# A change to a kernel

A Trainium2 kernel in raw Bass. Each change is traced through the code before it is run; then its result is given, and at the end why.

## The inputs

From the reference program:

~~~python
D_MODEL = 1024
BATCH = 1
SEQ = 256
DEPTH = 2
GRID_W = 64
N_META = 16
HEAD_DIM = 64
N_Q_HEADS = D_MODEL // HEAD_DIM
N_KV_HEADS = 4
GROUP = N_Q_HEADS // N_KV_HEADS
QKV_WIDTH = (N_Q_HEADS + 2 * N_KV_HEADS) * HEAD_DIM
Q_BLOCK = 128
ROPE_AXIS = HEAD_DIM // 2
ROPE_THETA = 10000.0
D_RNN = D_MODEL
N_RG_BLOCKS = 4
RG_BW = D_RNN // N_RG_BLOCKS
CONV_W = 4
CONV_LEFT = 2
RG_C = 8.0
D_FF = 2816
N_ATTN = (DEPTH + 1) // 2
N_REC = DEPTH // 2
NORM_EPS = 1e-6
kernel_name = "hybrid_gqa_rglru_macaron_encoder"
_drawn_inputs = setup_inputs
def setup_inputs(seed: int = 0) -> dict:
    key = jax.random.key(seed)
    ks = jax.random.split(key, 20)
    nrm = lambda k, shape, fan_in: jax.random.normal(k, shape, jnp.float32) * (fan_in ** -0.5)
    a0 = jax.random.uniform(ks[14], (N_REC, 2, D_RNN), jnp.float32, 0.9, 0.999)
    return {
        "x": jax.random.normal(ks[0], (BATCH, SEQ, D_MODEL), jnp.float32),
        "meta_tokens": jax.random.normal(ks[1], (N_META, D_MODEL), jnp.float32),
        "norm_gains": 1.0 + 0.05 * jax.random.normal(ks[2], (DEPTH, 6, D_MODEL), jnp.float32),
        "ffn_w_in": nrm(ks[3], (DEPTH, 2, D_MODEL, 2 * D_FF), D_MODEL),
        "ffn_w_out": nrm(ks[4], (DEPTH, 2, D_FF, D_MODEL), D_FF),
        "attn_w_qkv": nrm(ks[5], (N_ATTN, D_MODEL, QKV_WIDTH), D_MODEL),
        "attn_q_gain": 1.0 + 0.05 * jax.random.normal(ks[6], (N_ATTN, HEAD_DIM), jnp.float32),
        "attn_k_gain": 1.0 + 0.05 * jax.random.normal(ks[7], (N_ATTN, HEAD_DIM), jnp.float32),
        "attn_w_o": nrm(ks[8], (N_ATTN, N_Q_HEADS * HEAD_DIM, D_MODEL), N_Q_HEADS * HEAD_DIM),
        "rec_w_in": nrm(ks[9], (N_REC, D_MODEL, 2 * D_RNN), D_MODEL),
        "rec_conv_w": nrm(ks[10], (N_REC, CONV_W, D_RNN), CONV_W),
        "rec_conv_b": 0.01 * jax.random.normal(ks[11], (N_REC, D_RNN), jnp.float32),
        "rec_gate_w": nrm(ks[12], (N_REC, 2, 2, N_RG_BLOCKS, RG_BW, RG_BW), RG_BW),
        "rec_gate_b": 0.01 * jax.random.normal(ks[13], (N_REC, 2, 2, D_RNN), jnp.float32),
        "rec_lambda": jnp.log(a0) - jnp.log1p(-a0),
        "rec_w_out": nrm(ks[15], (N_REC, D_RNN, D_MODEL), D_RNN),
    }
def setup_inputs(seed=0):
    import zlib
    import numpy as np
    out = dict(_drawn_inputs(seed))
    spreads = {}
    factors = {'rec_conv_b': 4.296, 'rec_gate_b': 34.252}
    for name, (base, spread) in spreads.items():
        noise = np.random.default_rng([zlib.crc32(name.encode()), seed]).standard_normal(out[name].shape)
        drawn = base * np.exp(spread * noise) if base else spread * noise
        out[name] = __import__('jax').numpy.asarray(drawn.astype(out[name].dtype))
    for name, factor in factors.items():
        out[name] = (out[name] * factor).astype(out[name].dtype)
    return out
~~~

## The kernel

This version passes the check below. Parts that the changes do not touch are left out, as marked.

~~~python
from contextlib import ExitStack
import numpy as np
import concourse.bass as bass
from concourse import mybir
ALU = mybir.AluOpType
ACT = mybir.ActivationFunctionType
F32 = mybir.dt.float32
F32R = mybir.dt.float32r
AX_X = mybir.AxisListType.X
P = 128
D = 1024
KC = D // P
SEQ = 256
META = 16
L = SEQ + META
FF = 2816
FC = FF // P
HD = 64
NKV = 4
# ... lines 20 to 28 left out
EPS = 1e-6
WEIGHT_SLOTS = 4
UNIT_TILES = 16
OUT_K = (6, 6, 5, 5)
TOK = [(0, P), (P, P), (2 * P, L - 2 * P)]
KT = 96
KTOK = [0, KT, L - KT]
OVERLAP = 2 * KT - KTOK[2]
FFN_IN_UNITS = FC
FFN_OUT_UNITS = 4 * len(OUT_K)
FFN_UNITS = FFN_IN_UNITS + FFN_OUT_UNITS
U_QKV = FFN_UNITS
U_WO = U_QKV + 6
U_FFN = [0, U_WO + 4, U_WO + 4 + FFN_UNITS, 0]
U_REC = U_FFN[2] + FFN_UNITS
# ... lines 44 to 50 stand in the diff
C_ID, C_ONES, C_BONES, C_ROT, C_COS, C_SIN = 0, P, P + 1, P + 3, 2 * P + 3, 2 * P + 3 + L
C_N = 2 * P + 3 + 2 * L
NPROJ = 6
TILES_S = 9
def shape_constants():
    c = np.zeros((P, C_N), np.float32)
    c[:, C_ID:C_ID + P] = np.eye(P)
    half = HD // 2
    for m in range(P):
        if m % HD < half:
# ... lines 61 to 77 left out
def build(nc, x, meta, gains, ffn_in, ffn_out, w_qkv, q_gain, k_gain, w_o, rec_in, conv_w, conv_b,
          gate_w, gate_b, lam, rec_out, consts, out):
    ctx = ExitStack()
    with ctx:
        def sb(name, shape, dt=F32):
            return ctx.enter_context(nc.sbuf_tensor(name, shape, dt))
        def sem(name):
            return ctx.enter_context(nc.semaphore(name))
        h = sb("h", [P, KC, L])
        xh, xl = sb("xh", [P, KC, L], F32R), sb("xl", [P, KC, L], F32R)
        raw = sb("raw", [P, WEIGHT_SLOTS, UNIT_TILES * P])
        wh = sb("wh", [P, WEIGHT_SLOTS, UNIT_TILES * P], F32R)
        wl = sb("wl", [P, WEIGHT_SLOTS, UNIT_TILES * P], F32R)
        mg = sb("mg", [P, KC, L])
        cst = sb("cst", [P, C_N])
        vec_a = sb("vec_a", [P, 96])
        vec_h = sb("vec_h", [P, 96])
        vec_b = sb("vec_b", [P, VB])
        tmp = sb("tmp", [P, 8, L])
        pad = sb("pad", [P, 2, L + 4])
        sqb = sb("sqb", [P, 2, L])
        sqh = sb("sqh", [P, 2, L])
        acc = sb("acc", [P, L])
        hacc = sb("hacc", [P, L])
        r = sb("r", [P, L])
# ... lines 103 to 108 stand in the diff
        c4 = sb("c4", [P, 2, KC])
        c8 = sb("c8", [P, 2, KC])
        qg = sb("qg", [P, 2])
        nmax = sb("nmax", [P, NKV * TILES_S])
        rsum = sb("rsum", [P, NKV * TILES_S])
        rinv = sb("rinv", [P, NKV * TILES_S])
# ... lines 115 to 122 stand in the diff
            pass
        with nc.sbuf_tensor("xch", [P, 2, 2, L], F32R) as xch, nc.sbuf_tensor("xcl", [P, 2, 2, L], F32R) as xcl, \
                nc.sbuf_tensor("xc", [P, 2, 2, L], F32) as xc, nc.sbuf_tensor("gr", [P, 2, 2, 2, L], F32) as gr, \
                nc.sbuf_tensor("gi", [P, 2, 2, 2, L], F32) as gi, nc.sbuf_tensor("gw", [P, 2, 2, 2, L], F32) as gw, \
                nc.sbuf_tensor("gm", [P, 2, 2, 2, L], F32) as gm:
            pass
        ctx.enter_context(nc.sbuf_tensor("region", [P, 2 * FC * L], F32))
        bank = [ctx.enter_context(nc.psum_tensor(f"bank{i}", [P, 512], F32)) for i in range(8)]
# ... lines 131 to 133 left out
        S_BANK = (bank[0], bank[1], bank[6], bank[7])
        ident = cst[:, C_ID:C_ID + P]
        rotm = cst[:, C_ROT:C_ROT + P]
        head_mean_w = cst[:, C_BONES:C_BONES + 2]
        mean_w = cst[:, C_ONES:C_ONES + 1]
        cos = cst[:, C_COS:C_COS + L]
        sin = cst[:, C_SIN:C_SIN + L]
# ... lines 141 to 146 stand in the diff
        s_xin = sem("tokens_landed")
        landed = [sem(f"landed{i}") for i in range(WEIGHT_SLOTS)]
        wh_ready, w_ready, out_unit_used = sem("wh_ready"), sem("w_ready"), sem("out_unit_used")
        vecs_t, x_trans = sem("vecs_transposed"), sem("x_transposed")
        lam_a, lam_v = sem("lambda_act"), sem("lambda_dve")
        h_ready, xh_ready, x_ready = sem("h_ready"), sem("xh_ready"), sem("x_ready")
        hsq_ready, hacc_step, pre_sum, pre_root, rc_ready, r_spread, r_ready = (sem(n) for n in (
            "hsq_ready", "hacc_step", "pre_sum", "pre_root", "rc_ready", "r_spread", "r_ready"))
        gu_done, gate_scaled, silu_done, up_scaled, a_full, ah_ready, a_ready = (sem(n) for n in (
            "gu_done", "gate_scaled", "silu_done", "up_scaled", "a_full", "ah_ready", "a_ready"))
        proj_done, sq_ready, mg_ready, acc_step, post_sum, post_root, rt_ready, rt_spread, mg_scaled = (sem(n) for n in (
            "proj_done", "sq_ready", "mg_ready", "acc_step", "post_sum", "post_root", "rt_ready", "rt_spread", "mg_scaled"))
        qk_done, q_squared, q_gained, q_sum, q_step, q_root, q_rot, q_cos, q_sin, q_roped, q_spread, q_final = (sem(n) for n in (
            "qk_done", "q_squared", "q_gained", "q_sum", "q_step", "q_root", "q_rot", "q_cos", "q_sin", "q_roped", "q_spread", "q_final"))
        v_done, rsq_ready, v_ready, k_dup = (sem(n) for n in ("v_done", "rsq_ready", "v_ready", "k_dup"))
        s_done, nmax_ready, p_exp, p_inv, p_norm, t_done, pt_ready, pv_done, oh_ready, o_ready = (sem(n) for n in (
            "s_done", "nmax_ready", "p_exp", "p_inv", "p_norm", "t_done", "pt_ready", "pv_done", "oh_ready", "o_ready"))
        xr_done, pad_zero, xr_scaled, conv_step, xch_ready, xcl_ready = (sem(n) for n in (
            "xr_done", "pad_zero", "xr_scaled", "conv_step", "xch_ready", "xcl_ready"))
        g_done, sig_done, exp_done, tanh_done, rec_step, root_done, ix_done, b_done, scan_done, ysum_done = (sem(n) for n in (
# ... lines 167 to 174 stand in the diff
        for u in range(UNITS):
            gates = U_REC <= u < U_ROUT and REC_ORDER[u - U_REC][0] == "g"
            count[u % WEIGHT_SLOTS] += 64 if gates else 16
            landed_at.append(count[u % WEIGHT_SLOTS])
        def slot(u):
            return u % WEIGHT_SLOTS
        def y_part(high, c):
            if c < 4:
                return (xch if high else xcl)[:, c // 2, c % 2, :]
            return (xh if high else xl)[:, c, :]
        FFN_OF_PROJ = {0: 0, 2: 1, 3: 2, 5: 3}
        X_OF_FFN = (0, 2, 3, 5)
        PRE_GAIN = [(0, 0), (0, 2), (0, 4), (1, 0), (1, 2), (1, 4)]
        POST_GAIN = [(0, 1), (0, 3), (0, 5), (1, 1), (1, 3), (1, 5)]
        PROJ_BANKS = {n: ((4, 5), (0, 1), (0, 1), (2, 3)) if n in FFN_OF_PROJ else ((0, 1), (2, 3), (4, 5), (0, 1)) for n in range(NPROJ)}
# ... lines 190 to 195 stand in the diff
            if t == 0:
                return pt[:, j % 2, :, :, 2 * P:L], src.rearrange("p (c g q) -> p c g q", c=3, g=GROUP)[:, :, :, 16:32]
            g, half = divmod(t - 1, 2)
            return pt[:, j % 2, :, g, P * half:P * half + P], src.rearrange("p (c q) -> p c q", c=3)
# ... lines 200 to 206 left out
        def _(sp):
            def load(u, it, kn, src):
                if u >= WEIGHT_SLOTS:
                    sp.wait_ge(w_ready, u - WEIGHT_SLOTS + 1 + WEIGHT_SLOTS * it)
                dst = raw[:, slot(u), 0:kn * 256].rearrange("p (k c) -> p k c", k=kn)
                sp.dma_start(dst, src).then_inc(landed[slot(u)], 16)
            def ffn(n):
                u0 = U_FFN[n]
                vin = ffn_in[n // 2, n % 2].rearrange("(k p) c -> p k c", p=P)
                vout = ffn_out[n // 2, n % 2].rearrange("(k p) c -> p k c", p=P)
                def pair(u, it, col):
                    load(u, it, KC, vin[:, :, bass.ds(col, 256)])
                    load(u + 1, it, KC, vin[:, :, bass.ds(col + FF, 256)])
                pair(u0, 0, 0)
                pair(u0 + 2, 0, 256)
                if n == 0:
                    vectors()
                with sp.Fori(0, 4) as it:
# ... lines 225 to 235 stand in the diff
                sp.dma_start(vrow[V_GATEB:V_LAM, 1, :], gate_b.rearrange("d g (c p) -> (d g c) p", p=P)).then_inc(s_vec, 16)
                sp.dma_start(vrow[V_LAM:V_QG, 1, :], lam.rearrange("d (c p) -> (d c) p", p=P)).then_inc(s_vec, 16)
                for row, gain in ((V_QG, q_gain), (V_KG, k_gain)):
                    sp.dma_start(vrow[row:row + 1, 1, :].rearrange("a (n p) -> a n p", n=2),
                                 gain.rearrange("(a b p) -> a b p", a=1, b=1).broadcast_to([1, 2, HD])).then_inc(s_vec, 16)
                sp.dma_start(cst[:, C_ROT:C_N], consts[:, C_ROT:C_N]).then_inc(s_rope, 16)
            sp.dma_start(tok_in[META:P, 0, :], x[0:P - META, :]).then_inc(s_xin, 16)
            sp.dma_start(tok_in[:, 1, :], x[P - META:2 * P - META, :]).then_inc(s_xin, 16)
            sp.dma_start(vrow[:, 0, :], gains.rearrange("l i (c p) -> (l i c) p", p=P)).then_inc(s_in, 16)
# ... lines 245 to 254 left out
            for j, what in enumerate(REC_ORDER):
                n, u = int(what[1]), U_REC + j
                if what[0] == "g":
                    sp.wait_ge(w_ready, u - WEIGHT_SLOTS + 1)
                    dst = raw[:, slot(u), :].rearrange("p (g k c) -> p g k c", g=4, k=2)
                    for g in range(4):
                        sp.dma_start(dst[:, g], gate_w[g // 2, g % 2, n].rearrange("(k p) c -> p k c", p=P)).then_inc(landed[slot(u)], 16)
                else:
                    c0 = (D if what[0] == "x" else 0) + 256 * n
                    load(u, 0, KC, v[:, :, c0:c0 + 256])
            v = rec_out.rearrange("(k p) c -> p k c", p=P)
# ... lines 266 to 276 stand in the diff
            def product(dst, u, tile, mh, ml, first, last):
                a = wh[:, slot(u), tile * P:(tile + 1) * P]
                b = wl[:, slot(u), tile * P:(tile + 1) * P]
                pe.matmul(dst, b, mh, start=first, stop=False)
                pe.matmul(dst, a, ml, start=False, stop=False)
                return pe.matmul(dst, a, mh, start=False, stop=last)
            def keep_warm(products, dst):
                for _ in range(products):
                    pe.matmul(dst[:, 0:P], ident, ident, start=True, stop=True)
# ... lines 286 to 309 left out
            def ffn(n):
                u0, f0, x0, t0, pj = U_FFN[n], n * FC, X_OF_FFN[n] * KC, FFN_T0[n], X_OF_FFN[n]
                tiles = [[(bank[ffn_banks(m)[part]][:, t0:L], u0 + part, m) for m in range(2)] for part in range(2)]
                for step in ([tiles[0] + tiles[1]] if n else tiles):
                    pe.wait_ge(w_ready, step[-1][1] + 1)
# ... lines 315 to 319 left out
                if n == 0:
                    pe.wait_ge(s_vec, 16 * 6)
                    pe.transpose(bank[6][:, 0:VB], vrow[0:VB, 1, :], ident[0:VB, 0:VB]).then_inc(vecs_t, 1)
                def mtile(u, it, m, banks, f, before):
                    if before is not None:
                        pe.wait_ge(up_scaled, before + 1 + WEIGHT_SLOTS * it)
                    for part in range(2):
                        if m == 0:
                            pe.wait_ge(w_ready, u + 1 + part + WEIGHT_SLOTS * it)
                        for k in range(KC):
                            last = product(bank[banks[part]][:, t0:L], u + part, 2 * k + m,
                                           xh[:, k, t0:L], xl[:, k, t0:L], k == 0, k == KC - 1)
                            if f == f0 + 2 and part == 0 and k == 3:
                                spread_r(X_OF_FFN[n])
                    last.then_inc(gu_done, 1)
                def pair(p, it):
                    for j in range(2):
                        m = 2 * p + j
# ... lines 338 to 349 stand in the diff
                    for j, kn in enumerate(OUT_K):
                        pe.wait_ge(w_ready, v0 + 4 * g + j + 1 + WEIGHT_SLOTS * it)
                        for m in range(2):
                            if check and j == 0:
                                pe.wait_ge(mg_ready, 8 * pj + 2 * g + m - 1 + 2 * it)
                            for k in range(kn):
                                if g == 0 and m == 0:
                                    pe.wait_ge(a_ready, f0 + k0 + k + 1)
# ... lines 358 to 384 left out
            def projection(pj, u0, ready, step, part):
                t0 = PROJ_T0[pj]
                for g in range(4):
                    pe.wait_ge(w_ready, u0 + g + 1)
                    order = [(k, m) for k in range(KC) for m in range(2)] if g == 0 else [(k, m) for m in range(2) for k in range(KC)]
                    for k, m in order:
# ... lines 391 to 395 left out
                            pe.wait_ge(ready, k // step + 1)
                        last = product(bank[PROJ_BANKS[pj][g][m]][:, t0:L], u0 + g, 2 * k + m,
                                       part(True, k)[:, t0:L], part(False, k)[:, t0:L], k == 0, k == KC - 1)
# ... lines 399 to 404 stand in the diff
                    pe.wait_ge(x_ready, KC + k + 1)
                    for m in range(KT_N):
                        last = product(bank[m][:, 0:L], U_QKV, 2 * k + m, xh[:, k, :], xl[:, k, :], k == 0, k == KC - 1)
                        if k == KC - 1:
                            last.then_inc(qk_done, 1)
                    for c, a in enumerate(KTOK):
                        dst = bank[2 + c][0:KT, 0:NKV * HD]
                        wv_h = wh[:, slot(U_QKV + 1), k * 256:(k + 1) * 256]
                        wv_l = wl[:, slot(U_QKV + 1), k * 256:(k + 1) * 256]
# ... lines 414 to 436 left out
                for t in range(KT_N, QKT):
                    if t % 2 == 0:
                        pe.wait_ge(w_ready, U_QKV + 2 + (t - KT_N) // 2 + 1)
# ... lines 440 to 452 left out
                def scores(a):
                    j, t = divmod(a, TILES_S)
                    dst = S_BANK[a % 4]
# ... lines 456 to 463 left out
                    else:
                        g, half = divmod(t - 1, 2)
# ... lines 466 to 478 left out
                def weigh(j, g):
                    a, pair = j * TILES_S + 2 * g + 2, 2 * j + g // 2
# ... lines 481 to 514 left out
            def recurrent():
# ... lines 516 to 524 left out
                for j, what in enumerate(REC_ORDER[2:], 2):
# ... lines 526 to 528 left out
                    pe.wait_ge(w_ready, u + 1)
# ... lines 530 to 539 left out
                    else:
# ... lines 541 to 544 left out
                        for m in range(2):
# ... lines 546 to 550 left out
                            last.then_inc(xr_done if x_part else e_done, 1)
            pe.wait_ge(s_in, 16 * 2)
            pe.transpose(bank[4][:, 0:96], vrow[:, 0, :], ident[0:96, 0:96]).then_inc(vecs_t, 1)
            pe.wait_ge(s_xin, 64)
            for c in range(KC):
                if c >= 4:
                    pe.wait_ge(h_ready, c - 3)
# ... lines 558 to 565 left out
            projection(1, U_WO, o_ready, 1, lambda high, c: (xh if high else xl)[:, c, :])
            ffn(1)
            ffn(2)
            recurrent()
            pe.wait_ge(sig_done, 8 * NB)
# ... lines 571 to 583 stand in the diff
                act.wait_ge(landed[slot(u)], landed_at[u] + 16 * it)
                if freed is not None:
                    act.wait_ge(*freed)
                act.activation(wh[:, slot(u), 0:kn * 256], raw[:, slot(u), 0:kn * 256], ACT.Copy).then_inc(wh_ready, 1)
            def x_high(n, c):
                t0 = PROJ_T0[n - 1] if n else 0
                g = GAIN(*PRE_GAIN[n], c)
                act.wait_ge(h_ready, 8 * n + c + 1)
                act.activation(xh[:, c, t0:L], h[:, c, t0:L], ACT.Copy, scale=vec_a[:, g:g + 1]).then_inc(xh_ready, 1)
            def h_square(n, c):
# ... lines 594 to 596 left out
                act.activation(sqh[:, c % 2, t0:L], h[:, c, t0:L], ACT.Square).then_inc(hsq_ready, 1)
# ... lines 598 to 601 left out
            def root_of_h(n):
                act.wait_ge(pre_sum, n + 1)
                act.activation(rc_pre[:, :], SUM_PRE[0:KT, SC:SC + 3], ACT.Sqrt, bias=EPS).then_inc(pre_root, 1)
            def square_tile(pj, m, b, it=0):
# ... lines 606 to 610 left out
                act.activation(sqb[:, m % 2, t0:L], bank[b][:, t0:L], ACT.Square).then_inc(sq_ready, 1)
                if isinstance(it, int):
                    act.activation(mg[:, m, t0:L], bank[b][:, t0:L], ACT.Copy, scale=gains_of[:, g:g + 1]).then_inc(mg_ready, 1)
                else:
                    act.activation(mg[:, bass.ds(2 * it + m, 1), t0:L].rearrange("p a l -> p (a l)"), bank[b][:, t0:L],
                                   ACT.Copy, scale=gains_of[:, bass.ds(2 * it + g, 1)]).then_inc(mg_ready, 1)
            def root_of_projection(pj):
                act.wait_ge(post_sum, pj + 1)
                act.activation(rc_post[:, :], SUM_POST[0:KT, SC:SC + 3], ACT.Sqrt, bias=EPS).then_inc(post_root, 1)
            loads = [0]
            def load_table(func):
                if loads[0]:
                    act.wait_ge(table_loaded, loads[0])
                loads[0] += 1
                act.activation(warm[:, 1:2], warm[:, 0:1], func).then_inc(table_loaded, 1)
            def lambda_exponents():
# ... lines 627 to 629 left out
                act.activation(small[:, 1, :], small[:, 0, :], ACT.Exp, scale=-1.0).then_inc(lam_a, 1)
            def ffn(n, after):
                u0, f0, t0, pj = U_FFN[n], n * FC, FFN_T0[n], X_OF_FFN[n]
                def silu(m, it=0):
                    b = m % 2
                    act.wait_ge(gate_scaled, f0 + m + 1 + 4 * it)
                    if f0 + m >= 2:
                        act.wait_ge(a_full, f0 + m - 1 + 4 * it)
                    act.activation(sl[:, b, t0:L], gp[:, b, t0:L], ACT.Silu).then_inc(silu_done, 1)
                def hidden_high(m, it=0):
                    b = m % 2
                    act.wait_ge(a_full, f0 + m + 1 + 4 * it)
                    act.activation(ah[:, m, t0:L] if isinstance(it, int) else
                                   ah[:, bass.ds(4 * it + m, 1), t0:L].rearrange("p a l -> p (a l)"),
                                   aa[:, b, t0:L], ACT.Copy).then_inc(ah_ready, 1)
                def pair(p, it=0):
                    for m in (2 * p, 2 * p + 1):
                        silu(m, it)
# ... lines 648 to 654 stand in the diff
                silu(0)
                silu(1)
                high(u0 + 5, 0)
# ... lines 658 to 669 stand in the diff
                        next_unit(g, j, it, (out_unit_used, used))
                    square_tile(pj, 2 * g, PROJ_BANKS[pj][g][0], it)
                    square_tile(pj, 2 * g + 1, PROJ_BANKS[pj][g][1], it)
                    if g < 3:
                        next_unit(g, 3, it, None)
                def next_unit(g, j, it, freed):
                    if g < 3:
                        high(u0 + FFN_IN_UNITS + 4 * g + j + 4, it, OUT_K[j], freed)
                    elif after:
                        high(u0 + FFN_UNITS + j, 0, KC, freed)
                if n == 0:
                    lambda_exponents()
                load_table(ACT.Sqrt)
                group(0)
                with act.Fori(0, 2) as it:
# ... lines 685 to 690 stand in the diff
                    square_tile(pj, 2 * g + 1, PROJ_BANKS[pj][g][1])
                    if g < 3:
                        high(u0 + g + 4, 0)
                root_of_projection(pj)
            def attention():
                def squared(t):
# ... lines 697 to 699 left out
                    act.activation(qs[:, t % 2, :], bank[t % 2][:, 0:L], ACT.Square).then_inc(q_squared, 1)
# ... lines 701 to 704 left out
                    act.activation(qp[:, t % 2, :], bank[t % 2][:, 0:L], ACT.Copy, scale=qg[:, g:g + 1]).then_inc(q_gained, 1)
                def root(t):
                    act.wait_ge(q_step, 3 * t + 1)
                    v = hs[:, t].rearrange("p c g -> p (c g)")
                    act.activation(v, v, ACT.Sqrt, bias=EPS).then_inc(q_root, 1)
# ... lines 710 to 727 left out
                def exponent(a):
# ... lines 729 to 731 left out
                    act.activation(prow[:, a % 4, :], S_BANK[a % 4][:, 0:L], ACT.Exp, bias=nmax[:, a:a + 1],
                                   accum_out=rsum[:, a:a + 1]).then_inc(p_exp, 1)
                def place(a):
# ... lines 735 to 737 left out
                    dst, src = turned_tile(a)
# ... lines 739 to 755 left out
            def recurrent():
# ... lines 757 to 767 left out
                def gates(n, d):
                    for o in range(8 * n + 4 * d, 8 * n + 4 * d + 4):
# ... lines 770 to 773 left out
                        dst = (gr, gi)[g % 2][:, n % 2, d, i, :]
                        v = V_GATEB + g * KC + 2 * n + i
                        act.activation(dst, GATE_BANKS[o % 4][:, 0:L], ACT.Sigmoid, bias=vec_b[:, v:v + 1]).then_inc(sig_done, 1)
                def exponents(n, d):
                    act.wait_ge(sig_done, 8 * n + 4 * d + 4)
                    for i in range(2):
                        act.activation(gw[:, n % 2, d, i, :], gr[:, n % 2, d, i, :], ACT.Exp,
                                       scale=c8[:, d, 2 * n + i:2 * n + i + 1]).then_inc(exp_done, 1)
                def tangents(n, d):
                    act.wait_ge(exp_done, 4 * n + 2 * d + 2)
                    for i in range(2):
                        act.activation(gr[:, n % 2, d, i, :], gr[:, n % 2, d, i, :], ACT.Tanh,
                                       scale=c4[:, d, 2 * n + i:2 * n + i + 1]).then_inc(tanh_done, 1)
# ... lines 787 to 854 left out
            act.dma_start(tok_in[0:META, 0, :], meta).then_inc(s_xin, 16)
            act.dma_start(tok_in[0:L - 2 * P, 2, :], x[2 * P - META:SEQ, :]).then_inc(s_xin, 16)
# ... lines 857 to 873 left out
            high(U_WO + 3 + 4, 0)
            ffn(1, True)
            make_x(3)
            high(U_FFN[1] + FFN_UNITS + 3, 0)
            ffn(2, True)
            make_x(4)
            recurrent()
            projection(4, U_ROUT)
# ... lines 882 to 890 stand in the diff
                dve.wait_ge(wh_ready, u + 1 + WEIGHT_SLOTS * it)
                w = raw[:, slot(u), 0:kn * 256]
                dve.tensor_tensor(wl[:, slot(u), 0:kn * 256], w, wh[:, slot(u), 0:kn * 256].bitcast(F32), ALU.subtract).then_inc(w_ready, 1)
            def low_x(n, c):
                t0 = PROJ_T0[n - 1] if n else 0
                g = GAIN(*PRE_GAIN[n], c)
                dve.wait_ge(xh_ready, 8 * n + c + 1)
                dve.scalar_tensor_tensor(xl[:, c, t0:L], h[:, c, t0:L], vec_a[:, g:g + 1], xh[:, c, t0:L].bitcast(F32),
                                         ALU.mult, ALU.subtract).then_inc(x_ready, 1)
            def rc_of_h(n):
                dve.wait_ge(pre_root, n + 1)
                dve.reciprocal(rc_pre[:, :], rc_pre[:, :]).then_inc(rc_ready, 1)
# ... lines 903 to 907 left out
            def add_squares(pj, m, it=0):
# ... lines 909 to 911 left out
                dve.tensor_tensor(acc[:, t0:L], acc[:, t0:L], sqb[:, m % 2, t0:L], ALU.add).then_inc(acc_step, 1)
            def clear_sum():
                dve.memset(acc[:, :], 0.0).then_inc(acc_step, 2)
            def residual(pj):
                n, t0 = pj + 1, PROJ_T0[pj]
                dve.wait_ge(post_root, pj + 1)
                dve.reciprocal(rc_post[:, :], rc_post[:, :]).then_inc(rt_ready, 1)
                dve.wait_ge(mg_ready, 8 * pj + 8)
                dve.wait_ge(rt_spread, pj + 1)
                def scale(c):
                    dve.tensor_tensor(mg[:, c, t0:L], mg[:, c, t0:L], SUM_POST[:, t0:L], ALU.mult).then_inc(mg_scaled, 1)
# ... lines 923 to 941 stand in the diff
                if n == 0:
                    dve.wait_ge(vecs_t, 2)
                    dve.tensor_copy(vec_b[:, :], bank[6][:, 0:VB]).then_inc(vec_ready, 1)
                def scaled(m, it=0):
                    banks = ffn_banks(m)
                    b = m % 2
                    dve.wait_ge(gu_done, f0 + m + 1 + 4 * it)
                    if f0 + m >= 2:
                        dve.wait_ge(silu_done, f0 + m - 1 + 4 * it)
                    dve.tensor_tensor(gp[:, b, t0:L], bank[banks[0]][:, t0:L], r[:, t0:L], ALU.mult).then_inc(gate_scaled, 1)
                    dve.tensor_tensor(up[:, b, t0:L], bank[banks[1]][:, t0:L], r[:, t0:L], ALU.mult).then_inc(up_scaled, 1)
                def hidden(m, it=0):
                    b = m % 2
                    dve.wait_ge(silu_done, f0 + m + 1 + 4 * it)
                    dve.wait_ge(up_scaled, f0 + m + 1 + 4 * it)
                    if f0 + m >= 2:
                        dve.wait_ge(ah_ready, f0 + m - 1 + 4 * it)
                    dve.tensor_tensor(aa[:, b, t0:L], sl[:, b, t0:L], up[:, b, t0:L], ALU.mult).then_inc(a_full, 1)
                def tile_low(m, it=0):
                    b = m % 2
                    dve.wait_ge(ah_ready, f0 + m + 1 + 4 * it)
                    if isinstance(it, int):
                        d, s = al[:, m, t0:L], ah[:, m, t0:L].bitcast(F32)
                    else:
                        d = al[:, bass.ds(4 * it + m, 1), t0:L].rearrange("p a l -> p (a l)")
                        s = ah[:, bass.ds(4 * it + m, 1), t0:L].bitcast(F32).rearrange("p a l -> p (a l)")
                    dve.tensor_tensor(d, aa[:, b, t0:L], s, ALU.subtract).then_inc(a_ready, 1)
                def pair(p, it=0):
                    for j in range(2):
                        scaled(2 * p + j, it)
                        hidden(2 * p + j, it)
# ... lines 973 to 979 stand in the diff
                hidden(0)
                hidden(1)
                tile_low(0)
                tile_low(1)
                low(u0 + 5, 0)
                pair(1)
                with dve.Fori(0, 3) as it:
                    pair(2, it)
                    pair(3, it)
# ... lines 989 to 994 stand in the diff
                    elif after:
                        low(u0 + FFN_UNITS + j, 0)
                def group(g, it=0):
# ... lines 998 to 1005 left out
                    dve.wait_ge(vec_ready, 3)
                    softplus()
                with dve.Fori(0, 2) as it:
# ... lines 1009 to 1014 stand in the diff
                        add_squares(pj, 2 * g)
                        add_squares(pj, 2 * g + 1)
                        low(u0 + g + 4, 0)
                residual(pj)
            def attention():
                def head_root_in(t):
                    dve.wait_ge(q_sum, t + 1)
                    dve.tensor_tensor(hs[:, t], QSUM[0:KT, 0:6].rearrange("p (c g) -> p c g", g=2),
                                      rsq[:, :].rearrange("p (c o) -> p c o", o=1).broadcast_to([KT, 3, 2]), ALU.mult).then_inc(q_step, 1)
                def head_factor(t):
                    dve.wait_ge(q_root, t + 1)
                    dve.reciprocal(hs[:, t], hs[:, t]).then_inc(q_step, 1)
                    dve.wait_ge(q_step, 3 * t + 2)
                    dve.tensor_tensor(hs[:, t], hs[:, t], rc_pre[:, :].rearrange("p (c o) -> p c o", o=1).broadcast_to([KT, 3, 2]),
                                      ALU.mult).then_inc(q_step, 1)
                def times_sin(t):
# ... lines 1031 to 1033 left out
                    dve.tensor_tensor(pad[:, t % 2, 0:L], ROTB[:, 0:L], sin, ALU.mult).then_inc(q_sin, 1)
                def final(t):
                    dve.wait_ge(q_roped, t + 1)
                    dve.wait_ge(q_spread, t + 1)
                    if t < KT_N:
                        dve.tensor_tensor(kd[:, 2 * t, :], qn[:, t % 2, :], QSCALE[:, 0:L], ALU.mult)
                        dve.tensor_tensor(kd[:, 2 * t + 1, :], qn[:, t % 2, :], QSCALE[:, 0:L], ALU.mult).then_inc(q_final, 1)
                    else:
                        dve.tensor_tensor(qt[:, t - KT_N, :], qn[:, t % 2, :], QSCALE[:, 0:L], ALU.mult).then_inc(q_final, 1)
                rc_of_h(1)
                dve.wait_ge(rc_ready, 2)
                dve.tensor_tensor(rsq[:, :], rc_pre[:, :], rc_pre[:, :], ALU.mult).then_inc(rsq_ready, 1)
                dve.wait_ge(v_done, 1)
                for c in range(3):
                    dve.tensor_scalar(vt[:, c, :], bank[2 + c][0:KT, 0:NKV * HD], rc_pre[:, c:c + 1], None, ALU.mult).then_inc(v_ready, 1)
# ... lines 1049 to 1228 left out
            dve.memset(pad[:, :, :], 0.0).then_inc(pad_zero, 1)
            dve.wait_ge(vecs_t, 1)
            dve.tensor_copy(vec_a[:, :], bank[4][:, 0:96]).then_inc(vec_ready, 1)
            dve.tensor_scalar(vec_h[:, :], bank[4][:, 0:96], 0.5, None, ALU.mult).then_inc(vec_ready, 1)
            dve.wait_ge(vec_ready, 2)
            for c in range(KC):
                dve.wait_ge(x_trans, c + 1)
                dve.tensor_copy(h[:, c, :], bank[4 + c % 4][:, 0:L]).then_inc(h_ready, 1)
# ... lines 1237 to 1250 left out
            low(U_FFN[1] + FFN_UNITS + 3, 0)
# ... lines 1252 to 1254 left out
            dve.memset(pad[:, :, 0:CONVL], 0.0).then_inc(pad_zero, 1)
            dve.memset(pad[:, :, CONVL + L:], 0.0).then_inc(pad_zero, 1)
            recurrent()
            projection(4, U_ROUT)
# ... lines 1259 to 1267 stand in the diff
                t0 = PROJ_T0[n - 1] if n else 0
                if n:
                    pool.wait_ge(pre_sum, n)
                for c in range(KC):
# ... lines 1272 to 1274 left out
                    else:
                        pool.wait_ge(hacc_step, 8 * n + c)
                        pool.tensor_tensor(hacc[:, t0:L], hacc[:, t0:L], sqh[:, c % 2, t0:L], ALU.add).then_inc(hacc_step, 1)
            def rotary():
                def times_cos(t):
# ... lines 1280 to 1282 left out
                    pool.tensor_tensor(qc[:, t % 2, :], qp[:, t % 2, :], cos, ALU.mult).then_inc(q_cos, 1)
                def roped(t):
# ... lines 1285 to 1288 left out
                    pool.tensor_tensor(qn[:, t % 2, :], qc[:, t % 2, :], pad[:, t % 2, 0:L], ALU.add).then_inc(q_roped, 1)
                pool.wait_ge(s_rope, 16)
                times_cos(0)
                for t in range(1, QKT):
                    times_cos(t)
                    roped(t - 1)
                    if t == KT_N + 1:
                        pool.wait_ge(q_final, KT_N)
                        pool.dma_start(kd[HD:P, 0:NKV:2, :], kd[0:HD, 0:NKV:2, :]).then_inc(k_dup, 16)
                        pool.dma_start(kd[0:HD, 1:NKV:2, :], kd[HD:P, 1:NKV:2, :]).then_inc(k_dup, 16)
                roped(QKT - 1)
            def recurrent():
# ... lines 1301 to 1305 left out
                def gated_input(n):
                    for d in range(2):
                        pool.wait_ge(sig_done, 8 * n + 4 * d + 4)
                        pool.tensor_tensor(gi[:, n % 2, d], gi[:, n % 2, d], xc[:, n % 2], ALU.mult).then_inc(ix_done, 1)
# ... lines 1310 to 1314 left out
                def y_sum(n):
# ... lines 1316 to 1373 left out
~~~

## The check

Each version is built for the chip and then run in the instruction-level simulator with its race detector on. The run must end, and the outputs must be finite and agree with the reference within bounds. A version can fail by a data race, a semaphore race, a deadlock, NaN or inf, wrong values, a read of memory that it has not written, or a refusal by the build. The simulator fills memory that was never written with NaN and refuses most reads of bytes that still belong to an earlier tile.

## Change 1, to the kernel above

~~~diff
--- before.py
+++ after.py
@@ -44,7 +44,9 @@
 REC_ORDER = ["x0", "x1", "e0", "g0", "g1", "x2", "x3", "e1", "g2", "g3", "e2", "e3"]
 U_ROUT = U_REC + len(REC_ORDER)
 U_FFN[3] = U_ROUT + 4
-UNITS = U_FFN[3] + FFN_UNITS
+LAST_K = (4, 4, 4, 4, 4, 2)
+U_LAST = U_FFN[3] + FFN_IN_UNITS
+UNITS = U_LAST + 2 * len(LAST_K)
 GAIN = lambda layer, i, c: (layer * 6 + i) * KC + c
 V_CONVW, V_CONVB, V_GATEB, V_LAM, V_QG, V_KG = 0, 32, 40, 72, 88, 89
 VB = 90
@@ -103,6 +105,8 @@
         rc_pre = sb("rc_pre", [KT, 3])
         rc_post = sb("rc_post", [KT, 3])
         rsq = sb("rsq", [KT, 3])
+        ysq = sb("ysq", [P, 2, 2])
+        yrt = sb("yrt", [P, 2, 2])
         hs = sb("hs", [KT, QKT, 3, 2])
         warm = sb("warm", [1, 2])
         small = sb("small", [P, 8, 16])
@@ -115,8 +119,7 @@
         prow = sb("prow", [P, 4, L])
         with nc.sbuf_tensor("ah", [P, FC, L], F32R) as ah, nc.sbuf_tensor("al", [P, FC, L], F32R) as al:
             pass
-        with nc.sbuf_tensor("tok_in", [P, 3, D], F32) as tok_in, nc.sbuf_tensor("vrow", [96, 2, P], F32) as vrow, \
-                nc.sbuf_tensor("tok_out", [P, 2, D], F32) as tok_out:
+        with nc.sbuf_tensor("tok_in", [P, 3, D], F32) as tok_in, nc.sbuf_tensor("vrow", [96, 2, P], F32) as vrow:
             pass
         with nc.sbuf_tensor("qt", [P, QT_N, L], F32) as qt, nc.sbuf_tensor("kd", [P, NKV, L], F32) as kd, \
                 nc.sbuf_tensor("vt", [KT, 3, NKV * HD], F32) as vt, nc.sbuf_tensor("pt", [KT, 2, 3, GROUP, L], F32) as pt:
@@ -141,6 +144,9 @@
         qp, qs, qn, qc = tmp[:, 0:2, :], tmp[:, 2:4, :], tmp[:, 4:6, :], tmp[:, 6:8, :]
         gp, sl, up, aa = qp, qs, qn, qc
         ys = tmp
+        h_tok, y_tok = (v[:, :, :].rearrange("p c l -> p (c l)")[:, 0:2 * D].rearrange("p (t c) -> p t c", t=2) for v in (mg, tmp))
+        last_gain = prow[:, :, :].rearrange("p c l -> p (c l)")[:, 0:D]
+        junk = pad[:, :, :].rearrange("p c l -> p (c l)")[:, 0:D // 2]
         s_in, s_vec = sem("gains_landed"), sem("vectors_landed")
         table_loaded, warm_set = sem("table_loaded"), sem("warm_set")
         s_rope = sem("rotary_tables_landed")
@@ -167,8 +173,11 @@
             "g_done", "sig_done", "exp_done", "tanh_done", "rec_step", "root_done", "ix_done", "b_done", "scan_done", "ysum_done"))
         e_done, e_scaled, gelu_done, y_full, yh_ready, y_ready = (sem(n) for n in (
             "e_done", "e_scaled", "gelu_done", "y_full", "yh_ready", "y_ready"))
-        out_t, s_out = sem("out_transposed"), sem("out_stored")
-        out_copied = [sem("out_copied0"), sem("out_copied1")]
+        s_out, s_gain = sem("out_stored"), sem("last_gain_landed")
+        h_turned, h_turned_copied = sem("h_turned"), sem("h_turned_copied")
+        last_unit_used, y_done, y_squared, y_sum, y_root, y_gained = (sem(n) for n in (
+            "last_unit_used", "y_done", "y_squared", "y_sum", "y_root", "y_gained"))
+        y_factor, out_ready = sem("y_factor"), [sem("out_ready0"), sem("out_ready1")]
         vec_ready = sem("vec_ready")
         last_b_done = sem("last_b_done")
         landed_at, count = [], [0] * WEIGHT_SLOTS
@@ -190,6 +199,8 @@
         PROJ_T0 = [META if n >= 4 else 0 for n in range(NPROJ)]
         FFN_T0 = [0, 0, 0, META]
         ACC = 8
+        def last_bank(half, t):
+            return bank[(4, 2)[half] + t]
         def turned_tile(a):
             j, t = divmod(a, TILES_S)
             src = bank[2 + a % 2][0:KT, 0:3 * P]
@@ -225,11 +236,24 @@
                     pair(u0 + 4, it, 512 * it + 512)
                     pair(u0 + 6, it, 512 * it + 768)
                 pair(u0 + 20, 0, 2560)
+                if n == 3:
+                    last_out(vout)
+                    return
                 with sp.Fori(0, 4) as it:
                     k0 = 0
                     for j, kn in enumerate(OUT_K):
                         load(u0 + FFN_IN_UNITS + j, it, kn, vout[:, k0:k0 + kn, bass.ds(256 * it, 256)])
                         k0 += kn
+            def last_out(vout):
+                sp.wait_ge(pv_done, 2 * NKV)
+                sp.wait_ge(xr_done, KC)
+                sp.dma_start(last_gain, gains[1, 5:6, :].broadcast_to([P, D])).then_inc(s_gain, 16)
+                for half in range(2):
+                    for j, kn in enumerate(LAST_K):
+                        u = U_LAST + len(LAST_K) * half + j
+                        sp.wait_ge(w_ready, u - WEIGHT_SLOTS + 1)
+                        dst = raw[:, slot(u), 0:kn * 512].rearrange("p (k c) -> p k c", k=kn)
+                        sp.dma_start(dst, vout[:, 4 * j:4 * j + kn, 512 * half:512 * half + 512]).then_inc(landed[slot(u)], 16)
             def vectors():
                 sp.dma_start(vrow[V_CONVW:V_CONVB, 1, :], conv_w.rearrange("j (c p) -> (j c) p", p=P)).then_inc(s_vec, 16)
                 sp.dma_start(vrow[V_CONVB:V_GATEB, 1, :], conv_b.rearrange("(c p) -> c p", p=P)).then_inc(s_vec, 16)
@@ -266,11 +290,11 @@
             for j in range(4):
                 load(U_ROUT + j, 0, KC, v[:, :, 256 * j:256 * j + 256])
             ffn(3)
-            for half in range(2):
-                cols = slice(D // 2 * half, D // 2 * (half + 1))
-                for t in range(2):
-                    sp.wait_ge(out_copied[t], half + 1)
-                    sp.dma_start(out[t * P:(t + 1) * P, cols], tok_out[:, t, cols]).then_inc(s_out, 16)
+            for t in range(2):
+                for half in range(2):
+                    cols = slice(D // 2 * half, D // 2 * (half + 1))
+                    sp.wait_ge(out_ready[t], half + 1)
+                    sp.dma_start(out[t * P:(t + 1) * P, cols], h_tok[:, t, cols]).then_inc(s_out, 16)
             sp.wait_ge(s_out, 16 * 4)
         @block.tensor
         def _(pe):
@@ -338,12 +362,23 @@
                         before = {2: None, 3: f0, 4: f0 + 1}.get(m, f0 + m - 2)
                         mtile(u0 + 2 * p, it, j, ffn_banks(m), f0 + m, before)
                 pair(1, 0)
+                if n == 3:
+                    turn_h(0)
                 pair(2, 0)
+                if n == 3:
+                    turn_h(1)
                 pair(3, 0)
+                if n == 3:
+                    turn_h(2)
                 with pe.Fori(0, 3) as it:
                     pair(4, it)
                     pair(5, it)
+                if n == 3:
+                    turn_h(3)
                 pair(10, 0)
+                if n == 3:
+                    last_out(f0)
+                    return
                 v0 = u0 + FFN_IN_UNITS
                 def group(g, it, banks, check):
                     k0 = 0
@@ -399,6 +434,33 @@
                         if k == KC - 1:
                             last.then_inc(proj_done, 1)
                 mean_of_projection(pj)
+            def turn_h(i):
+                t, half = divmod(i, 2)
+                if i:
+                    pe.wait_ge(h_turned_copied, i)
+                for c in range(4):
+                    last = pe.transpose(bank[6][:, c * P:(c + 1) * P], h[:, 4 * half + c, META + t * P:META + (t + 1) * P], ident)
+                last.then_inc(h_turned, 1)
+            def last_out(f0):
+                for half in range(2):
+                    for j, kn in enumerate(LAST_K):
+                        u = U_LAST + len(LAST_K) * half + j
+                        pe.wait_ge(w_ready, u + 1)
+                        final = j == len(LAST_K) - 1
+                        for k, t in [(k, t) for t in range(2) for k in range(kn)] if final else [(k, t) for k in range(kn) for t in range(2)]:
+                            f = 4 * j + k
+                            if half == 0 and t == 0:
+                                pe.wait_ge(a_ready, f0 + f + 1)
+                            dst = last_bank(half, t)[:, :]
+                            th, tl = (v[:, f, META + t * P:META + (t + 1) * P] for v in (ah, al))
+                            h512, l512 = (v[:, slot(u), 512 * k:512 * k + 512] for v in (wh, wl))
+                            pe.matmul(dst, th, l512, start=f == 0, stop=False)
+                            pe.matmul(dst, tl, h512, start=False, stop=False)
+                            last = pe.matmul(dst, th, h512, start=False, stop=f == FC - 1)
+                            if f == FC - 1:
+                                last.then_inc(y_done, 1)
+                        if not final:
+                            last.then_inc(last_unit_used, 1)
             def attention():
                 pe.wait_ge(w_ready, U_QKV + 2)
                 for k in range(KC):
@@ -571,13 +633,6 @@
             keep_warm(14, bank[6])
             projection(4, U_ROUT, y_ready, 2, y_part)
             ffn(3)
-            for c in range(KC):
-                pe.wait_ge(h_ready, 6 * KC + c + 1)
-                for t in range(2):
-                    last = pe.transpose(bank[2 * t + c // 4][:, (c % 4) * P:(c % 4 + 1) * P],
-                                        h[:, c, META + t * P:META + (t + 1) * P], ident)
-                    if c % 4 == 3:
-                        last.then_inc(out_t, 1)
         @block.scalar
         def _(act):
             def high(u, it, kn=KC, freed=None):
@@ -648,7 +703,7 @@
                         hidden_high(m, it)
                     for j in range(2):
                         out_unit = 2 * p + j + 4 - FFN_IN_UNITS
-                        high(u0 + 2 * p + j + 4, it, OUT_K[out_unit] if out_unit >= 0 else KC)
+                        high(u0 + 2 * p + j + 4, it, OUT_K[out_unit] if out_unit >= 0 and n < 3 else KC)
                 root_of_h(X_OF_FFN[n])
                 high(u0 + 4, 0, KC, (gu_done, f0 + 2))
                 load_table(ACT.Silu)
@@ -658,12 +713,27 @@
                 hidden_high(0)
                 hidden_high(1)
                 pair(1)
-                with act.Fori(0, 3) as it:
-                    pair(2, it)
-                    pair(3, it)
+                if n == 3:
+                    copy_h(0)
+                    pair(2)
+                    copy_h(1)
+                    pair(3)
+                    copy_h(2)
+                    with act.Fori(0, 2) as it:
+                        pair(4, it)
+                        pair(5, it)
+                else:
+                    with act.Fori(0, 3) as it:
+                        pair(2, it)
+                        pair(3, it)
                 pair(8)
                 pair(9)
+                if n == 3:
+                    copy_h(3)
                 pair(10)
+                if n == 3:
+                    last_out()
+                    return
                 def group(g, it=0):
                     for j in range(3):
                         used = 12 * n + 3 * g + j + 1 + 3 * it
@@ -685,6 +755,29 @@
                     group(1, it)
                 group(3)
                 root_of_projection(pj)
+            def copy_h(i):
+                t, half = divmod(i, 2)
+                act.wait_ge(h_turned, i + 1)
+                act.activation(h_tok[:, t, 512 * half:512 * half + 512], bank[6][:, :], ACT.Copy).then_inc(h_turned_copied, 1)
+            def last_out():
+                load_table(ACT.Sqrt)
+                for i in range(5):
+                    high(U_LAST + 4 + i, 0, KC, (last_unit_used, i + 1))
+                def squares(half, t):
+                    act.wait_ge(y_done, 2 * half + t + 1)
+                    if half + t:
+                        act.wait_ge(y_squared, 2 * half + t)
+                    act.activation(junk, last_bank(half, t)[:, :], ACT.Square, accum_out=ysq[:, t, half:half + 1]).then_inc(y_squared, 1)
+                high(U_LAST + 9, 0, KC, (y_done, 2))
+                squares(0, 0)
+                squares(0, 1)
+                high(U_LAST + 10, 0, KC, (last_unit_used, 6))
+                high(U_LAST + 11, 0, 2 * LAST_K[-1], (last_unit_used, 7))
+                for t in range(2):
+                    squares(1, t)
+                    act.wait_ge(y_sum, t + 1)
+                    act.wait_ge(y_squared, 3 + t)
+                    act.activation(yrt[:, t, 1:2], ysq[:, t, 1:2], ACT.Sqrt, scale=4.0 / D, bias=yrt[:, t, 0:1]).then_inc(y_root, 1)
             def projection(pj, u0):
                 for g in range(4):
                     square_tile(pj, 2 * g, PROJ_BANKS[pj][g][0])
@@ -882,9 +975,6 @@
             make_x(5)
             high(U_ROUT + 3 + 4, 0)
             ffn(3, False)
-            for i, t in ((0, 0), (0, 1), (1, 1)):
-                act.wait_ge(out_t, 2 * i + t + 1)
-                act.activation(tok_out[:, t, 512 * i:512 * i + 512], bank[2 * t + i][:, :], ACT.Copy).then_inc(out_copied[t], 1)
         @block.vector
         def _(dve):
             def low(u, it, kn=KC):
@@ -923,19 +1013,12 @@
                 def add(c):
                     dve.wait_ge(mg_scaled, 8 * pj + c + 1)
                     dve.tensor_tensor(h[:, c, t0:L], h[:, c, t0:L], mg[:, c, t0:L], ALU.add).then_inc(h_ready, 1)
-                if n < NPROJ:
-                    for c in range(KC):
-                        scale(c)
-                        add(c)
-                        if c >= 1:
-                            low_x(n, c - 1)
-                    low_x(n, KC - 1)
-                else:
-                    scale(0)
-                    for c in range(KC):
-                        if c + 1 < KC:
-                            scale(c + 1)
-                        add(c)
+                for c in range(KC):
+                    scale(c)
+                    add(c)
+                    if c >= 1:
+                        low_x(n, c - 1)
+                low_x(n, KC - 1)
             def ffn(n, after):
                 u0, f0, t0, pj = U_FFN[n], n * FC, FFN_T0[n], X_OF_FFN[n]
                 r_of_h(X_OF_FFN[n])
@@ -973,7 +1056,7 @@
                         tile_low(2 * p + j, it)
                     for j in range(2):
                         out_unit = 2 * p + j + 4 - FFN_IN_UNITS
-                        low(u0 + 2 * p + j + 4, it, OUT_K[out_unit] if out_unit >= 0 else KC)
+                        low(u0 + 2 * p + j + 4, it, OUT_K[out_unit] if out_unit >= 0 and n < 3 else KC)
                 scaled(0)
                 scaled(1)
                 low(u0 + 4, 0)
@@ -989,6 +1072,9 @@
                 pair(8)
                 pair(9)
                 pair(10)
+                if n == 3:
+                    last_out()
+                    return
                 def next_unit(g, j, it):
                     if g < 3:
                         low(u0 + FFN_IN_UNITS + 4 * g + j + 4, it, OUT_K[j])
@@ -1009,6 +1095,31 @@
                     group(1, it)
                 group(3)
                 residual(pj)
+            def last_out():
+                def gained(half, t):
+                    cols = slice(512 * half, 512 * half + 512)
+                    dve.wait_ge(y_done, 2 * half + t + 1)
+                    dve.wait_ge(s_gain, 16)
+                    dve.tensor_tensor(y_tok[:, t, cols], last_bank(half, t)[:, :], last_gain[:, cols], ALU.mult).then_inc(y_gained, 1)
+                for i in range(6):
+                    low(U_LAST + 4 + i, 0)
+                for t in range(2):
+                    dve.wait_ge(y_squared, t + 1)
+                    dve.tensor_scalar(yrt[:, t, 0:1], ysq[:, t, 0:1], 4.0 / D, 4.0 * EPS, ALU.mult, ALU.add).then_inc(y_sum, 1)
+                    gained(0, t)
+                low(U_LAST + 10, 0)
+                low(U_LAST + 11, 0, 2 * LAST_K[-1])
+                dve.wait_ge(h_turned_copied, 4)
+                for t in range(2):
+                    gained(1, t)
+                    dve.wait_ge(y_root, t + 1)
+                    dve.reciprocal(yrt[:, t, 1:2], yrt[:, t, 1:2]).then_inc(y_factor, 1)
+                    dve.wait_ge(y_factor, t + 1)
+                    for half in range(2):
+                        cols = slice(512 * half, 512 * half + 512)
+                        dve.wait_ge(y_gained, 2 + t + 1)
+                        dve.scalar_tensor_tensor(h_tok[:, t, cols], y_tok[:, t, cols], yrt[:, t, 1:2], h_tok[:, t, cols],
+                                                 ALU.mult, ALU.add).then_inc(out_ready[t], 1)
             def projection(pj, u0):
                 for g in range(4):
                     if g < 3:
@@ -1259,9 +1370,6 @@
             low(U_ROUT + 3 + 4, 0)
             clear_sum()
             ffn(3, False)
-            dve.wait_ge(out_t, 3)
-            dve.wait_ge(out_copied[0], 1)
-            dve.tensor_copy(tok_out[:, 0, 512:1024], bank[1][:, :]).then_inc(out_copied[0], 1)
         @block.gpsimd
         def _(pool):
             def sum_squares(n):
~~~

### Trace

1. Hunks in order.
   - Units: `LAST_K = (4,4,4,4,4,2)`, `U_LAST`, and `UNITS` with 12 last units in place of 16.
   - Buffers: `ysq` and `yrt` added, 16 bytes a partition each. `tok_out` leaves the shared region.
   - Views: `h_tok` over `mg`, `y_tok` over `tmp`, `last_gain` over `prow`, `junk` over `pad`.
   - Semaphores: `out_t` and `out_copied` go. `s_gain`, `h_turned`, `h_turned_copied`, `last_unit_used`, `y_*` and `out_ready` come.
   - `last_bank`: half 0 uses banks 4 and 5, half 1 uses banks 2 and 3.
   - SP: `last_out` loads 512-wide units, and the output stores read `h_tok`.
   - PE: `turn_h` into bank 6 and `last_out`; the final transposes go.
   - ACT: the loop is split for n == 3, with `copy_h` and `last_out`; the old copies go.
   - DVE: `residual` loses its last branch, and `last_out` replaces the tail copy.

2. Space and views. The two new buffers hold 32 bytes together. The printed tensors add up as: `h` 8704, `xh`/`xl` 17408, the weights 98304, `mg` 8704, `cst` 3212, the vectors 1128, `tmp` 8704, `pad` 2208, squares 4352, `acc`/`hacc`/`r` 3264, `prow` 4352 and `region` 47872, which is 208212, plus about 1400 of small ones. The limit is about 208 KiB. The left-out lines prevent an exact total, but about 3 KiB remains against the 32 bytes of the new buffers. The views fit: 2048 of 2176 elements for `mg` and `tmp`, 1024 of 1088 for `prow`, 512 of 552 for `pad`.

3. Do the weight units line up? With `out_unit = 2 * p + j + 4 - 22`, pair 9 makes U_LAST+0 and +1, and pair 10 makes +2 and +3. A unit with K = 4 holds 4·512 = 2048 columns, which equals `KC * 256`. The last holds 2·512 = 1024, which equals `2 * LAST_K[-1] * 256`. U_LAST+5 is converted at full width although half is new; its upper half holds U_LAST+1's landed bytes, finite and unused by PE. The sum of `LAST_K` is 22 = FC. Each SP load waits for `w_ready` of unit u-4, so `raw` is free.

4. Can ACT overwrite `wh` before PE is done? PE increments `last_unit_used` for j = 0..4, giving 1..5 in half 0 and 6..10 in half 1; j = 5 uses `y_done`. `high(U_LAST + 4 + i)` waits for i+1, covering units 0..4. U_LAST+9 replaces unit 5 and waits for `y_done` 2. U_LAST+10 waits for 6 (unit 6) and +11 for 7 (unit 7). `low` follows through `wh_ready`. Each wait matches the slot's last reader.

5. Does the split ACT loop still cover every pair? For n == 3 it runs pairs 0 to 3, then `Fori(0, 2)` with pairs 4,5 and 6,7, then 8, 9, 10. PE turns h after pairs 1, 2, 3 and 9. ACT copies after pairs 1, 2, 3 and 9. `turn_h(1)` needs `copy_h(0)`, which ACT reaches after pair 1 and which needs nothing of PE's pair 3. `turn_h(3)` needs copy 3, given after ACT's pair 3. Units u0+20 and u0+21 are converted in `pair(8)`, before `copy_h(3)`. No cycle forms.

6. Is bank 6 free for `turn_h`? The definitions of `SUM_PRE`, `SUM_POST` and `ffn_banks` are left out. If a norm sum sits there, PE has passed `up_scaled` for m = 0 in pair 1, so `r` was made, and the residual of projection 4 precedes `x_ready`. The printed `PROJ_BANKS` puts the first ffn output group on 4 and 5. No printed line shows a conflict on bank 6. The four transposes fill all 512 columns, and `copy_h(i)` waits for `h_turned` i+1 while the next turn waits for the copy.

7. Are the reused buffers free? `copy_h(0)` writes `mg` after PE's turn, hence after the residual's adds. `y_tok` is written after `low(U_LAST + 9)`, whose chain needs `y_done` 2 and thus all 22 `a_ready`; every reader of `tmp` in the ffn is finished. `last_gain` is filled after `wait_ge(pv_done, 2 * NKV)`, past the attention's `prow` reads, and DVE waits for `s_gain` 16. `junk` is written long after the convolution, each Square waiting for the previous `y_squared`.

8. Are the product groups legal? The stationary operand is 128×128 float32r, the moving one 512 columns, the output one whole bank. `start` is true only at f = 0, once per bank per half. Bank 4/5 is free of old tiles because later mtiles waited for `up_scaled`. Banks 2/3 are first written after `a_ready` reached f0+22, so all `scaled` reads are done.

9. Does the arithmetic hold? `yrt[:, t, 0:1]` is 4/D·s0 + 4·EPS. The ACT Sqrt adds 4/D·s1, giving twice the root mean square with EPS, and the reciprocal gives the half factor that `vec_h` supplied before. The gain row is `gains[1, 5]`. `y_gained` reaches 3 with `gained(1, 0)` and 4 with `gained(1, 1)`, matching `2 + t + 1`. `out_ready[t]` counts 1 and 2, one per half, matching SP.

10. Who reads each output bank, and when? Half 0: ACT `squares(0, 0)` reads bank 4 after `y_done` 1. DVE first executes `dve.wait_ge(y_squared, t + 1)` and only then `gained(0, t)`. So bank 4 and bank 5 are read by ACT first and then by DVE, in order.

11. Half 1: ACT `squares(1, 0)` waits for `y_done` 3 and `y_squared` 2, then reads all of bank 2. DVE runs `gained(1, 0)` after `h_turned_copied` 4, `y_done` 3 and `s_gain` 16, and reads all of bank 2. Is there a `y_squared` 3 wait on DVE? The only `y_squared` waits there are 1 and 2, in the half 0 loop. The wait on `y_root` 1 stands after `gained(1, 0)`. In the other direction, ACT waits for `y_sum` and `y_squared`, and `y_sum` comes from half 0, so nothing makes ACT wait for `y_gained`.

12. Do the two accesses really meet? Before PE ends tile t = 0 of half 1, ACT has finished `high(U_LAST + 11)` and DVE has finished `low(U_LAST + 11)`, since PE's last unit needs its `w_ready`. Both engines then stand at the same `y_done` 3. Both start on bank 2, all four quadrants, at nearly one time. For t = 1, ACT's `squares(1, 1)` and DVE's `gained(1, 1)` on bank 3 are also unordered.

13. Does read against read count? The Trainium skill's page on PSUM says two different engines on one bank and quadrant at once raise `PSUM_COLLISION`, ScalarE read with VectorE read included, with wrong data for the readers. So the pair is a bank conflict. Whether the simulator's detector reports two reads is not settled by any printed line. The printed part of the passing code never lets two engines read one bank freely: `square_tile` reads twice on ACT, and `scaled` reads on DVE alone.

14. Weighing. Units, slots, counts, buffers and arithmetic close. One access stays open: DVE's `gained(1, t)` against ACT's `squares(1, t)` on banks 2 and 3, with only the shared `y_done` before both. The forecast is a PSUM bank conflict, first on bank 2. The remaining doubt is that both accesses are reads, which a detector of plain data races might let through.

Verdict before the run: it fails with a data race (chance of passing: 42 in 100).

### Result

The version failed with a data race.

~~~text
PsumBankConflict: PSUM bank conflict (core 0): DVE READ(bank2) and the earlier Activation READ(bank2) both use PSUM bank 2, partitions 0-31, and nothing orders them: the earlier instruction is Activation instruction #761 and engine DVE is only synchronized with Activation instructions through #760.
Prior Instruction I-9180 : ACT Activation wait:S[y_squared]>=2 out=[dt.float32@pad_set:[[552, 128], [1, 512]], dt.float32@ysq_set+1:[[4, 128], [1, 1]]] in=[dt.float32@bank2_set:[[512, 128], [1, 512]], 0, 1, 0] func=ActivationFunctionType.Square  update:S[y_squared]++1
Current Instruction I-11330 : DVE TensorTensor wait:S[last_gain_landed]>=16 out=[dt.float32@tmp_set+512:[[2176, 128], [1, 512]]] in=[dt.float32@bank2_set:[[512, 128], [1, 512]], dt.float32@prow_set+512:[[1088, 128], [1, 512]]] op=AluOpType.mult  update:S[y_gained]++1
~~~

## Trying a fix

Step 11 found it: Activation #761, waiting for `y_squared` 2, is `squares(1, 0)`; I-11330 is `gained(1, 0)`. Synchronization only through #760 leaves `bank2` open. DVE needs `y_squared` 3, and 4 for the same slip on bank 3, as half 0 already has.

~~~diff
--- before.py
+++ after.py
@@ -1112,4 +1112,5 @@
                 dve.wait_ge(h_turned_copied, 4)
                 for t in range(2):
+                    dve.wait_ge(y_squared, 3 + t)
                     gained(1, t)
                     dve.wait_ge(y_root, t + 1)
~~~

`squares(1, t)` raises `y_squared` to 3 + t, so DVE reads banks 2 and 3 only after ACT. ACT needs `y_done` and half 0's `y_sum`, never `y_gained`, so no cycle forms; count 4 follows count 3 through ACT's own wait. No space changes. The remaining risk is a later fault in the reciprocal, final adds or stores, though their counts close in the code, so passing is likely. Chance of passing: 90 in 100.

The patched version passed the check.

The pass confirms that ordering the half 1 reads of banks 2 and 3 removes the reported conflict; the patched version was not run on a chip. The added wait cures the fault for both banks. Only the overlap of two reads of one bank, the conflict itself, is given up. The `y_done` wait inside `gained` is now implied in half 1, as it already was in half 0, and is harmless. The check asks for no other change.

## Why change 1 failed

Two engines may not use one PSUM bank and quadrant at the same time, reads included. The Trainium skill's PSUM page states this, and a shared wait for the matmul gives no order between its readers. Before the change each final bank had one reader: ACT copied banks 0, 2 and 3, and DVE copied bank 1. By that page overlapping reads on a chip raise `PSUM_COLLISION` and mostly return wrong data; this was not run there.

The trace in hindsight. Steps 11 and 12 decided it, and both hold. The result settles step 13's doubt: the detector does report two reads of one bank. The message names only the pair on bank 2; the pair on bank 3 that step 12 also found is ordered by `y_squared` 4 in the patched version. Step 2's small buffers were an estimate, and the build got past it. Steps 6 and 8 rested on left-out lines for the norm sums and `ffn_banks`; the patched version keeps those banks and passes in the simulator.

To carry over. When a change lets two engines reach one PSUM bank and quadrant, be it by reads alone or in different columns, check that one engine's access waits for the other's completion, not merely that both wait for the same matmul.
